# A change to a kernel

A Trainium2 kernel in raw Bass. Each change is traced through the code before it is run; then its result is given, and at the end why.

## The inputs

From the reference program:

~~~python
D_MODEL = 1024
BATCH = 1
SEQ = 512
DEPTH = 2
HEAD_DIM = 64
A_HEADS = 6
A_PAIRS = ((128, 1), (512, 4), (2048, 16))
B_HEADS = 4
B_QK_DIM = 32
B_V_DIM = 2 * B_QK_DIM
C_HEADS = 6
C_Q_LORA = 256
C_KV_LORA = 128
C_NOPE = 64
C_ROPE = 32
C_V = 64
ROPE_THETA = 10000.0
MIX_WIDTH = (A_HEADS + B_HEADS + C_HEADS) * HEAD_DIM
A_COLS = 3 * A_HEADS * HEAD_DIM
B_COLS = B_HEADS * (2 * 2 * B_QK_DIM + B_V_DIM)
C_COLS = C_Q_LORA + C_KV_LORA + C_ROPE
IN_COLS = A_COLS + B_COLS + C_COLS
NUM_BUCKETS = 32
MAX_DISTANCE = 2048
BIAS_HEADS = A_HEADS + B_HEADS
FF_DIM = -(-8 * D_MODEL // (3 * 256)) * 256
Q_BLOCK = 128
DEEPNORM_ALPHA = (2 * DEPTH) ** 0.25
DEEPNORM_BETA = (8 * DEPTH) ** -0.25
LN_EPS = 1e-5
LATENT_EPS = 1e-6
SUBLN_EPS = 1e-5
DEPTH_2 = 1
GRID_W = 64
CTX_LEN = 256
RET_HEADS = 4
RET_QK_DIM = 256
RET_V_DIM = 512
RET_CHUNK = 128
CONV_DIM = D_MODEL
CONV_WIDTH = 31
D_FF = 2816
ROPE_BASE = 10000.0
EPS = 1e-6
N_MOD = 9
RET_QK_W = RET_HEADS * RET_QK_DIM
def setup_inputs(seed=0):
    out = dict(first_inputs(seed))
    for name, value in second_inputs(seed + 1).items():
        if name != "x":
            out[name + "_2"] = value
    return out
def setup_inputs(seed=0):
    import zlib
    import numpy as np
    out = dict(_drawn_inputs(seed))
    spreads = {}
    factors = {'q_norm_g': 6.09, 'kv_norm_g': 3.589}
    for name, (base, spread) in spreads.items():
        noise = np.random.default_rng([zlib.crc32(name.encode()), seed]).standard_normal(out[name].shape)
        drawn = base * np.exp(spread * noise) if base else spread * noise
        out[name] = __import__('jax').numpy.asarray(drawn.astype(out[name].dtype))
    for name, factor in factors.items():
        out[name] = (out[name] * factor).astype(out[name].dtype)
    return out
~~~

## The kernel

This version passes the check below. Parts that the changes do not touch are left out, as marked.

~~~python
import math
from contextlib import ExitStack
import numpy as np
import concourse.bass as bass
from concourse import mybir
F32 = mybir.dt.float32
F32R = mybir.dt.float32r
ALU = mybir.AluOpType
ACT = mybir.ActivationFunctionType
ADD, SUB, MUL, MAX, MIN = ALU.add, ALU.subtract, ALU.mult, ALU.max, ALU.min
D = 1024
S = 512
SC = 256
DEPTH = 2
FF = 2816
ALPHA = (2 * DEPTH) ** 0.25
HIDDEN = [range(0, 6), range(6, 12), range(12, 17), range(17, 22)]
CONV_W = 31
HEADS = 4
NEG = 1e30
FILL_A, FILL_B, FILL_C = 2.0, 2.3, 1.9
MODS_0 = 19
MODS_F = (17, 11)
NAB = 3
LAM_INIT = [0.8 - 0.6 * math.exp(-0.3 * l) for l in range(DEPTH)]
VECS = [("bmod", 72), ("ln", 64), ("qg", 4), ("kvg", 2), ("subln", 2), ("nf1", 8), ("nmix", 8), ("nf2", 8),
        ("fin", 8), ("gn", 16), ("convw", 8 * CONV_W), ("convb", 8), ("clnw", 8), ("clnb", 8), ("decay", 8)]
VOFF = {}
NVEC = 0
# ... lines 30 to 32 left out
def cols(first, n):
    return [range(first + 128 * i, first + 128 * i + 128) for i in range(n)]
def weight_plan():
    plan = []
    def panel(key, src, layer, ks, tiles, raw=False):
        plan.append({"key": key, "src": src, "layer": layer, "ks": list(ks), "tiles": tiles, "raw": raw})
    for m in range(36):
        panel(("mod", m), "w_mod_2", 0, range(8), cols(256 * m, 2), raw=True)
    def ffn(name, gate, up, down, layer, gcol, ucol):
        for g, js in enumerate(HIDDEN):
            for j in js:
                panel((name, "gu", j), (gate, up), layer, range(8), [cols(gcol + 128 * j, 1)[0], cols(ucol + 128 * j, 1)[0]])
            for f in range(0, 8, 2):
                panel((name, "down", g, f), down, layer, js, cols(128 * f, 2))
# ... lines 47 to 53 left out
        kr = list(range(2304, 2336))
# ... lines 55 to 59 left out
        uq = []
# ... lines 61 to 97 left out
    at = 0
# ... lines 99 to 109 left out
        view = out[p["at"]:p["at"] + p["blocks"] * 16384].reshape(128, len(p["ks"]), len(p["tiles"]), 128)
# ... lines 111 to 157 left out
class Lane:
    def __init__(self, sem):
        self.sem, self.n, self.ops, self.seen = sem, 0, [], {}
    def wait(self, tokens):
        for t in tokens:
            if t is None or t == ():
                continue
            if isinstance(t, list):
                self.wait(t)
            elif self.seen.get(id(t[0]), 0) < t[1]:
                self.seen[id(t[0])] = t[1]
                self.ops.append(("wait", t[0], t[1]))
    def run(self, op, w, signal=True):
        self.wait(w)
        if not signal:
            self.ops.append(("op", op, None, 0))
            return None
        self.n += 1
        self.ops.append(("op", op, self.sem, 1))
        return (self.sem, self.n)
    def last(self):
        return (self.sem, self.n)
    def replay(self, eng):
        for o in self.ops:
            if o[0] == "wait":
                eng.wait_ge(o[1], o[2])
            elif o[2] is None:
                o[1](eng)
            else:
                o[1](eng).then_inc(o[2], o[3])
class Slot:
    def __init__(self, ap, clock):
        self.ap, self.tokens, self.taken, self.clock, self.since = ap, [], False, clock, 0
    @property
    def free(self):
        return self.tokens
    @free.setter
    def free(self, tokens):
        self.clock[0] += 1
        self.tokens, self.taken, self.since = tokens, False, self.clock[0]
class Ring:
    def __init__(self, slots, clock):
        self.slots = [x if isinstance(x, Slot) else Slot(x, clock) for x in slots]
    def next(self):
        s = min((x for x in self.slots if not x.taken), key=lambda x: x.since)
        s.taken = True
        return s
def build(nc, a, out, stop=None):
    plan, _ = weight_plan()
    base = (nc.sbuf_base + 63) // 64 * 64
    KB = 1024
    ctx = ExitStack()
    with ctx:
        def sb(name, shape, kb, dt=F32):
            return nc.alloc_sbuf_tensor_at(name, shape, dt, offset=base + int(kb * KB))
        def sem(name):
            return ctx.enter_context(nc.semaphore(name))
        PE, AC, VE, GP, SP = (Lane(sem("s_" + n)) for n in ("pe", "act", "dve", "pool", "sp"))
        clock = [0]
        banks = [ctx.enter_context(nc.psum_tensor(f"ps{i}", [128, 512], F32)) for i in range(8)]
        PB = Ring([b[:, :] for b in banks[:4]], clock)
        OB = Ring([b[:, :] for b in banks[4:]], clock)
        AB = Ring(PB.slots + OB.slots[:NAB], clock)
        ZB = Ring(OB.slots[NAB:], clock)
        def act(o, i, func, w, scale=1.0, bias=0.0, accum=None):
            if accum is None:
                return AC.run(lambda e: e.activation(o, i, func, bias=bias, scale=scale), w)
            return AC.run(lambda e: e.activation(o, i, func, bias=bias, scale=scale, accum_out=accum), w)
        def copy(L, o, i, w):
            if L is AC:
                return act(o, i, ACT.Copy, w)
            return L.run(lambda e: e.tensor_copy(o, i), w)
        def tt(o, x, y, op, w, L=VE):
            return L.run(lambda e: e.tensor_tensor(o, x, y, op), w)
        def ts(o, x, s1, op0, w, s2=None, op1=None, L=VE):
            if op1 is None:
                return L.run(lambda e: e.tensor_scalar(o, x, s1, None, op0), w)
            return L.run(lambda e: e.tensor_scalar(o, x, s1, s2, op0, op1), w)
        def stt(o, x, s, y, op0, op1, w):
            return VE.run(lambda e: e.scalar_tensor_tensor(out=o, in0=x, scalar=s, in1=y, op0=op0, op1=op1), w)
        def recip(o, i, w):
            return VE.run(lambda e: e.reciprocal(o, i), w)
        def mm(o, l, r, start, stop, w=(), signal=False):
            return PE.run(lambda e: e.matmul(o, l, r, start=start, stop=stop), w, signal)
        def mm3(o, l, r, start, stop, w=(), signal=False):
            mm(o, l[0], r[0], start, False, w)
            mm(o, l[0], r[1], False, False)
            return mm(o, l[1], r[0], False, stop, signal=signal)
        def dma(L, o, i, w, s, n):
            L.wait(w)
            L.ops.append(("op", lambda e: e.dma_start(o, i), s, 16))
            return (s, 16 * n)
        def raw(ap):
            return ap.bitcast(F32)
        def split(o, i, w):
            t = copy(AC, o[0], i, w)
            return tt(o[1], i, raw(o[0]), SUB, [t, w])
        def rounded(o, i, w, b=None):
            return copy(AC, o[0], i, w) if b is None else act(o[0], i, ACT.Identity, w, bias=b)
        def rest(o, i, w, b=None):
            return tt(o[1], i, raw(o[0]), SUB, w) if b is None else stt(o[1], i, b, raw(o[0]), ADD, SUB, w)
        def chunks(n, first, second):
            for c in range(n + 1):
                if c < n:
                    first(c)
                if c > 0:
                    second(c - 1)
        wraw = [sb(f"wraw{i}", [128, 2048], 8 * i) for i in range(2)]
        whi = [sb(f"whi{i}", [128, 2048], 16 + 8 * i, F32R) for i in range(2)]
        wlo = [sb(f"wlo{i}", [128, 2048], 32 + 8 * i, F32R) for i in range(2)]
        X = sb("X", [128, 8, 512], 48)
        A1 = (sb("A1h", [128, 8, 512], 64, F32R), sb("A1l", [128, 8, 512], 80, F32R))
# ... lines 270 to 273 left out
        R = 101.75
        def v(name, i=0, n=1):
            return vec[:, VOFF[name] + i:VOFF[name] + i + n]
        sm_at = [0]
        def sm(n=1):
            sm_at[0] += n
            assert sm_at[0] <= 416
            return small[:, sm_at[0] - n:sm_at[0]]
        s_ld = [sem(f"s_ld{i}") for i in range(12)]
        s_w = [sem(f"s_w{i}") for i in range(2)]
        hl = [Slot(None, clock), Slot(None, clock)]
        rw = [Slot(None, clock), Slot(None, clock)]
        wd = a["wstream"]
        class Panel:
            pass
        stream = [p for p in plan if not p["raw"]]
        mods = [p for p in plan if p["raw"]]
        made = []
        def w_panel(q, buf, slot, s, n):
            w = q["blocks"] * 128
            src = bass.AP(wd.tensor, q["at"], [[w, 128], [1, w]])
            p = Panel()
            p.load, p.ready = dma(SP, buf[:, 0:w], src, slot.free, s, n), None
            p.n, p.nt, p.key, p.raw, p.buf = w, len(q["tiles"]), q["key"], q["raw"], buf
            return p
        def w_load(i):
            if i >= len(stream):
                return
            p = w_panel(stream[i], wraw[i % 2], rw[i % 2], s_w[i % 2], i // 2 + 1)
            p.i = i
            made.append(p)
        def w_prep(i):
            if i >= len(made) or made[i].ready is not None:
                return
            p = made[i]
            n = p.n
            h = copy(AC, whi[i % 2][:, 0:n], wraw[i % 2][:, 0:n], [p.load, hl[i % 2].free])
            l = tt(wlo[i % 2][:, 0:n], wraw[i % 2][:, 0:n], raw(whi[i % 2][:, 0:n]), SUB, [p.load, h, hl[i % 2].free])
            rw[i % 2].free = [l]
            p.ready = l
        at = [0]
        def w_take(key):
            i = at[0]
            at[0] += 1
            assert stream[i]["key"] == key, (stream[i]["key"], key)
            w_prep(i)
            w_prep(i + 1)
            return made[i]
        def w_block(p, k, t, n=1):
            o = (k * p.nt + t) * 128
            if p.raw:
                return p.buf[:, o:o + 128 * n]
            return whi[p.i % 2][:, o:o + 128 * n], wlo[p.i % 2][:, o:o + 128 * n]
        def w_done(p, tok):
            hl[p.i % 2].free = [tok]
            w_load(p.i + 2)
        class Op:
            def __init__(self, pair, n):
                self.pair, self.n, self.tok = pair, n, [None] * 32
                self.read = []
            def at(self, k, lo=0, hi=None):
                hi = self.n if hi is None else hi
                return self.pair[0][:, k, lo:hi], self.pair[1][:, k, lo:hi]
        def product(bank, p, t, op, k0=0, w=(), cs=None):
            nk = p.n // 128 // p.nt
            o = bank.ap[:, 0:op.n] if cs is None else bank.ap[:, cs:cs + op.n]
            tok = None
            for k in range(nk):
                tok = mm3(o, w_block(p, k, t), op.at(k0 + k), k == 0, k == nk - 1,
                          [p.ready, bank.free, op.tok[k0 + k], w] if k == 0 else [op.tok[k0 + k]], k == nk - 1)
            return tok
        def product2(p, op, tiles=(0, 1), k0=0, ring=None):
            nk = p.n // 128 // p.nt
            bs = [(ring or PB).next() for _ in tiles]
            toks = [None] * len(tiles)
            for k in range(nk):
                for i, t in enumerate(tiles):
                    b = bs[i]
                    toks[i] = mm3(b.ap[:, 0:op.n], w_block(p, k, t), op.at(k0 + k), k == 0, k == nk - 1,
                                  [p.ready, b.free if k == 0 else None, op.tok[k0 + k]], k == nk - 1)
            return bs, toks
        def tokens(p, accs, op, k0, k1, cstart):
            tok = None
            for k in range(k0, k1):
                for st, b in enumerate(accs):
                    n = 128 * p.nt
                    tok = mm3(b.ap[:, 0:n], op.at(k, 128 * st, 128 * st + 128), w_block(p, k - k0, 0, p.nt),
                              k == 0, k == 7, [p.ready, b.free if k == 0 else None, op.tok[k]], k == k1 - 1)
            return tok
        nld = [0]
        def ld(o, i):
            nld[0] += 1
            return dma(GP, o, i, [], s_ld[nld[0] - 1], 1)
        w_load(0)
        s_x = [sem(f"s_x{i}") for i in range(4)]
# ... lines 369 to 371 left out
        TB = sb("TB", [128, 11, 512], R)
# ... lines 373 to 392 left out
        MOD = sm(144)
# ... lines 394 to 423 left out
        def turn_tables():
            for h in range(10):
                b = PB.next()
                tm = mm(b.ap, flip, hk[:, h, :], True, True, [t_hk, t_mats, b.free], True)
                t_tb[h] = copy(VE if h % 2 else AC, TB[:, h, :], b.ap, [tm])
                b.free = [t_tb[h]]
        TMP = None
        RS = None
        def scratch(kb, name):
            nonlocal TMP, RS
            T = sb("tmp_" + name, [128, 4, 512], kb)
            TMP = Ring([T[:, i, :] for i in range(3)], clock)
            RS = Slot(T[:, 3, :], clock)
            hand_over()
            for s in TMP.slots + [RS]:
                s.free = [fence]
        fence = []
        def hand_over():
            nonlocal fence
            fence = [PE.last(), AC.last(), VE.last(), GP.last()]
        class Stat:
            def __init__(self, n, nch, square, src, ring=None, lag=2, acc=None):
                self.lag, self.acc = lag, acc
                self.n, self.nch, self.square, self.src, self.wait = n, nch, square, src, []
                self.b = None if acc else (ring or OB).next()
                self.ta = None
            def push(self, c, tok):
                n = self.n
                if self.acc:
                    o = self.acc.ap[:, 0:n]
                    if c >= self.nch - 2:
                        q, t, src = None, tok, self.src(c)
                        if self.square:
                            q = TMP.next()
                            src = q.ap[:, 0:n]
                            t = act(src, self.src(c), ACT.Square, [tok, q.free])
                        self.wait.append((c, src, t, q))
                    elif self.square and c == 0:
                        self.ta = act(o, self.src(c), ACT.Square, [tok, self.acc.free])
                    elif self.square:
                        q = TMP.next()
                        t = act(q.ap[:, 0:n], self.src(c), ACT.Square, [tok, q.free])
                        self.ta = tt(o, o, q.ap[:, 0:n], ADD, [self.ta, t], L=GP)
                        q.free = [self.ta]
                    elif c == 0:
                        self.ta = tok
                    else:
                        self.ta = tt(o, self.src(0) if c == 1 else o, self.src(c), ADD, [self.ta, tok, self.acc.free], L=GP)
                    return
                if len(self.wait) >= self.lag:
                    self.flush(1)
                if self.square:
                    q = TMP.next()
                    ta = act(q.ap[:, 0:n], self.src(c), ACT.Square, [tok, q.free])
                    self.wait.append((c, q.ap[:, 0:n], ta, q))
                else:
                    self.wait.append((c, self.src(c), tok, None))
            def flush(self, n):
                for _ in range(n):
                    c, s_, tok, q = self.wait.pop(0)
                    self.t = mm(self.b.ap[:, 0:self.n], ones, s_, c == 0, c == self.nch - 1,
                                [self.b.free if c == 0 else None, tok, t_mats], True)
                    if q is not None:
                        q.free = [self.t]
            def done(self):
                if self.acc:
                    self.b = OB.next()
                    self.t = mm(self.b.ap[:, 0:self.n], ones, self.acc.ap[:, 0:self.n], True, False,
                                [self.b.free, self.ta, t_mats], True)
                    self.acc.free = [self.t]
                self.flush(len(self.wait))
                return self.b, self.t
        def col_sum(srcs, toks, n, lhs=None, bank=None):
            b = (bank or PB).next()
            t = None
            for i, s in enumerate(srcs):
                t = mm(b.ap[:, 0:n], ones if lhs is None else lhs, s, i == 0, i == len(srcs) - 1,
                       [b.free if i == 0 else None, toks[i], t_mats], True)
            return b, t
        def square_sum(srcs, toks, n, lhs=None, bank=None):
            b = (bank or PB).next()
            t = None
            for i, s in enumerate(srcs):
                q = TMP.next()
                ta = act(q.ap[:, 0:n], s, ACT.Square, [toks[i], q.free])
                t = mm(b.ap[:, 0:n], ones if lhs is None else lhs, q.ap[:, 0:n], i == 0, i == len(srcs) - 1,
                       [b.free if i == 0 else None, ta, t_mats], True)
                q.free = [t]
            return b, t
        def rstd(b, t, n, count, eps):
            t = act(RS.ap[:, 0:n], b.ap[:, 0:n], ACT.Ln, [t, RS.free, t_e5, t_e6], scale=1.0 / count, bias=eps)
            b.free = [t]
            return act(RS.ap[:, 0:n], RS.ap[:, 0:n], ACT.Exp, [t], scale=-0.5)
        def layer_norm(src, nch, n, toks, eps, emit, total=None, gap=None):
            cnt = 128 * nch
            if total is None:
                total = Stat(n, nch, False, lambda c: src[:, c, 0:n])
                for c in range(nch):
                    total.push(c, toks[c])
            b, t = total.done()
            if gap:
                gap(2)
            sq = Stat(n, nch, True, lambda c: src[:, c, 0:n])
            for c in range(nch):
                tc = stt(src[:, c, 0:n], b.ap[:, 0:n], -1.0 / cnt, src[:, c, 0:n], MUL, ADD, [t, toks[c]])
                sq.push(c, tc)
            b.free = [tc]
            b, t = sq.done()
            if gap:
                gap(4)
            t = rstd(b, t, n, cnt, eps)
            emit(nch, t)
            RS.free = [VE.last()]
        def rms_mod(src, op, nch, n, toks, eps, sc, sh, w=(), t_sc=None, total=None, gap=None):
            if total is None:
                total = Stat(n, nch, True, lambda c: src[:, c, 0:n])
                for c in range(nch):
                    total.push(c, toks[c])
            b, t = total.done()
            if gap:
                gap(5)
            t = rstd(b, t, n, 128 * nch, eps)
            qs, tr = {}, {}
            def first(c):
                q = qs[c] = TMP.next()
                ta = stt(q.ap[:, 0:n], src[:, c, 0:n], sc(c), RS.ap[:, 0:n], MUL, MUL, [t, t_sc, q.free])
                tr[c] = rounded(op.at(c), q.ap[:, 0:n], [ta, w], sh and sh(c))
            def second(c):
                op.tok[c] = rest(op.at(c), qs[c].ap[:, 0:n], [tr[c], w], sh and sh(c))
                qs[c].free = [op.tok[c]]
            chunks(nch, first, second)
            RS.free = [VE.last()]
        mod_made = []
        s_md = [sem(f"s_md{i}") for i in range(2)]
        mraw = [Slot(None, clock), Slot(None, clock)]
        MW = [sb(f"MW{i}", [128, 2048], T0 + 28 + 8 * i) for i in range(2)]
        MH = (sb("MWh", [128, 2048], T0 + 44, F32R), sb("MWl", [128, 2048], T0 + 52, F32R))
# ... lines 561 to 563 left out
        def mod_load():
            m = len(mod_made)
            if m < mod_limit[0]:
                mod_made.append(w_panel(mods[m], MW[m % 2], mraw[m % 2], s_md[m % 2], m // 2 + 1))
        def mod_begin(limit, guard):
            mod_limit[0] = limit
            for s_ in mraw + mrow.slots:
                s_.free = [guard]
            mod_load()
            mod_load()
# ... lines 574 to 586 left out
        def mod_prep():
            m = mod_n[0]
            if m < mod_limit[0] and m < len(mod_made) and not mod_begun[0]:
                p = mod_made[m]
                h = copy(AC, MH[0][:, :], p.buf[:, :], [p.load, mhl.free])
                p.ready = tt(MH[1][:, :], p.buf[:, :], raw(MH[0][:, :]), SUB, [h, p.load, mhl.free])
                mraw[m % 2].free = [p.ready]
        mod_begun = [False]
# ... lines 595 to 623 left out
        def mod_fill(n=4 * 36):
            for _ in range(n):
                if mod_n[0] >= mod_limit[0]:
                    break
                next(mod_gen)
            if mod_n[0] >= mod_limit[0]:
                mod_turn()
        def mod_step(more):
            m = mod_n[0]
            while mod_n[0] == m and m < mod_limit[0]:
                mod_fill(1)
            if more:
                mod_prep()
        def mod(i, c, who):
            k = 2 * (8 * i + c) + who
            return MOD[:, k:k + 1]
        def gated(p, stream, jj, silu_tmp):
# ... lines 641 to 661 left out
            yield
        def ffn(name, streams, silu_tmp, last=None, early=(), between=None, mods=0):
            for g, js in enumerate(HIDDEN):
                if g == 2 and between:
# ... lines 666 to 691 left out
        QA = sb("QA", [128, 3, 512], T0)
        KA = sb("KA", [128, 3, 512], T0 + 6)
        VA = sb("VA", [128, 4, 384], T0 + 12)
        QB = sb("QB", [128, 2, 512], T0 + 18)
        KB_ = sb("KBt", [128, 2, 512], T0 + 22)
        VB = sb("VB", [128, 4, 256], T0 + 26)
        QC = sb("QC", [96, 6, 512], T0)
        KC = [sb("KCa", [96, 3, 512], T0 + 12), sb("KCb", [96, 3, 512], 80)]
        VC = sb("VC", [128, 4, 384], 64)
        LQ = (sb("LQh", [128, 2, 512], T0 + 30, F32R), sb("LQl", [128, 2, 512], T0 + 34, F32R))
        LK = (sb("LKh", [128, 1, 512], T0 + 38, F32R), sb("LKl", [128, 1, 512], T0 + 40, F32R))
        KR = sb("KR", [128, 512], T0 + 42)
        PP = sb("PP", [128, 4, 512], T0 + 44)
        PT = sb("PT", [128, 2, 13, 128], T0 + 52)
        HA = sb("HA", [128, 3, 512], T0 + 65)
        LR = HA[:, 1:3, :]
        HSh = sb("HSh", [128, 3, 512], T0 + 18, F32R)
        HSl = [sb(f"HSl{i}", [128, 512], (T0 + 24, T0 + 71, T0 + 73)[i], F32R)[:, :] for i in range(3)]
        HID = (sb("HIDh", [128, 6, 512], T0, F32R), sb("HIDl", [128, 6, 512], T0 + 12, F32R))
        SIL = sb("SIL", [128, 2, 512], T0 + 24)
        scratch(T0 + 71, "a")
        nm, le, rl = sm(24), sm(24), sm(24)
        HC = sb("HC", [128, 8, 256], R)
        HIDC = (sb("HIDCh", [128, 6, 256], R + 8, F32R), sb("HIDCl", [128, 6, 256], R + 14, F32R))
        HIDM = (sb("HIDMh", [128, 6, 512], R + 24, F32R), sb("HIDMl", [128, 6, 512], R + 36, F32R))
# ... lines 717 to 722 left out
        def t_m(i):
            return t_mod[4 * i:4 * i + 4]
        def scaled(o, name, i, who):
            return stt(o, MODv[:, i, :, who], 1.0, v(name, 0, 8), ADD, MUL, [t_m(i), t_vec])
        def halved(o, i, who):
            return ts(o, MODv[:, i, :, who], 0.5, MUL, [t_m(i)])
        def col(ap):
            return lambda c: ap[:, c:c + 1]
        def context():
            rms_mod(HC, opC, 8, 256, [t_hc] * 8, eps6, col(m1c), lambda c: mod(0, c, 1), w=[fence], t_sc=[t1b, t_m(0)])
        def early_context():
            for jj in range(2):
                early.append(w_take((("ffn1",), "gu", jj)))
                yield from gated(early[jj], (opC, hidc, None), jj, sil)
        def gap(n):
            for i in range(n):
                if i % 3 == 2:
                    mod_fill(1)
                else:
                    next(fill, None)
# ... lines 743 to 747 left out
        def copy_out(o, i, w):
            evac_flip[0] += 1
            return copy(AC if evac_flip[0] % 2 else VE, o, i, w)
        pr = Ring([PP[:, i, :] for i in range(4)], clock)
        pt = Ring([PT[:, i, :, :] for i in range(2)], clock)
        for l in range(DEPTH):
# ... lines 754 to 757 left out
            def out_to(dst, toks, c, s, b, t):
                if s == 1.0:
                    toks[c] = copy_out(dst[:, c, :], b.ap, [t, start])
                else:
                    toks[c] = act(dst[:, c, :], b.ap, ACT.Copy, [t, start], scale=s)
                b.free = [toks[c]]
# ... lines 764 to 785 left out
            def scores(qk, i):
                qap, kap, toks = qk
                b = AB.next()
                t = mm(b.ap[:, 0:128 * (i + 1)], qap[:, 128 * i:128 * i + 128], kap[:, 0:128 * (i + 1)], True, True,
                       [b.free, toks], True)
                return b, t
# ... lines 792 to 821 left out
            def turn(q, tp, i, dst):
                b = AB.next()
                t = None
                for kt in range(i + 1):
                    src, o = q.ap[:, 128 * kt:128 * kt + 128], b.ap[:, 128 * kt:128 * kt + 128]
                    t = PE.run(lambda e, src=src, o=o: e.transpose(o, src, ident), [b.free, tp, t_mats], kt == i)
                q.free = [t]
                o = dst.ap[:, i:4 * i + 1:3, :]
                te = copy_out(o, b.ap[:, 0:128 * (i + 1)].rearrange("p (k n) -> p k n", n=128), [t, dst.free])
                b.free = [te]
                return te
# ... lines 833 to 885 left out
            opQ, opK = Op(LQ, 512), Op(LK, 512)
            shared = {}
            def tile(p, i, op, every):
                nk = p.n // 128 // p.nt
                b = AB.next()
                t = None
                for k in range(nk):
                    t = mm3(b.ap, w_block(p, k, i), op.at(k), k == 0, k == nk - 1,
                            [p.ready, b.free if k == 0 else None, op.tok[k]], k == nk - 1)
                    if k % every == every - 1 and k < nk - 1:
                        yield
                shared["b"], shared["t"] = b, t
            def rest_of_projections():
                t_lr = [None] * 2
                p = w_take(("cq",))
                st = Stat(512, 2, True, lambda c: LR[:, c, :], AB)
                for i in range(2):
                    yield from tile(p, i, opA1, 2)
                    yield
                    b = shared["b"]
                    t_lr[i] = copy(AC, LR[:, i, :], b.ap, [shared["t"], start])
                    b.free = [t_lr[i]]
                    st.push(i, t_lr[i])
                    yield
                w_done(p, shared["t"])
                p = w_take(("ckv",))
                yield from tile(p, 1, opA1, 2)
                yield
                b, t = shared["b"], shared["t"]
                rms_mod(LR, opQ, 2, 512, t_lr, eps6, lambda c: v("qg", 2 * l + c), None, w=[start], t_sc=t_vec, total=st)
                q = TMP.next()
                ta = copy(AC, q.ap[64:96, :], b.ap[96:128, :], [t, q.free])
                tv = tt(KR[64:96, :], b.ap[64:96, :], rope[64:96, 0, :], MUL, [t, ta, t_rope, start])
                b.free = [tv]
                ta = tt(q.ap[64:96, :], q.ap[64:96, :], rope[64:96, 1, :], MUL, [ta, t_rope])
                shared["kr"] = tt(KR[64:96, :], KR[64:96, :], q.ap[64:96, :], ADD, [ta, tv])
                q.free = [shared["kr"]]
                yield
                yield from tile(p, 0, opA1, 2)
                w_done(p, shared["t"])
                yield
                b = shared["b"]
                tl = copy(AC, LR[:, 0, :], b.ap, [shared["t"], opQ.tok[0:2]])
                b.free = [tl]
                st = Stat(512, 1, True, lambda c: LR[:, c, :], AB)
                st.push(0, tl)
                yield
                dst2 = [(QB, t_qb, i, -(32 ** -0.5)) for i in range(2)] + [(KB_, t_kb, i, 1.0) for i in range(2)]
                for n in range(2):
                    p = w_take(("qkB", n))
                    for i in range(2):
                        yield from tile(p, i, opA1, 2)
                        yield
                        out_to(*dst2[2 * n + i], shared["b"], shared["t"])
                        if n == 0 and i == 0:
                            rms_mod(LR, opK, 1, 512, [tl], eps6, lambda c: v("kvg", l), None, w=[start], t_sc=t_vec, total=st)
                            shared["lr"] = opK.tok[0]
                        yield
                    w_done(p, shared["t"])
                p = w_take(("vB",))
                for s4 in range(4):
                    b = AB.next()
                    for k in range(8):
                        t = mm3(b.ap[:, 0:256], opA1.at(k, 128 * s4, 128 * s4 + 128), w_block(p, k, 0, 2), k == 0, k == 7,
                                [p.ready, b.free if k == 0 else None, opA1.tok[k]], k == 7)
                        if k == 3:
                            yield
                    yield
                    t_vb[s4] = copy_out(VB[:, s4, :], b.ap[:, 0:256], [t, start])
                    b.free = [t_vb[s4]]
                    yield
                w_done(p, t)
                shared["projected"] = t
            ha_tok = [None] * 3
            def to_ha(c, ob, t):
                ha_tok[c] = copy(AC, HA[:, c, :], ob.ap, [t, start, shared.get("lr") if c else None])
                ob.free = [ha_tok[c]]
                yield
            def to_heads(c, ob, t):
                opH.tok[5 + c] = split(opH.at(5 + c), ob.ap, [t, shared["projected"]])
                ob.free = [opH.tok[5 + c]]
                yield
            def sub_norm(c, ob, t):
# ... lines 969 to 974 left out
                yield
                tr = rstd(b, tm, 512, 64, eps5)
                q = TMP.next()
                tv = stt(q.ap, ob.ap, sbl[l], RS.ap, MUL, MUL, [tr, ta, q.free, t_sbl[l]])
                ob.free = [tv]
                RS.free = [tv]
                opH.tok[3 + c] = split(opH.at(3 + c), q.ap, [tv, shared["projected"]])
                q.free = [opH.tok[3 + c]]
            def rows(t_, h):
                r = 64 * (h % 2)
                return t_[r:r + 64, h // 2, :]
            def mrows(t_, h, m):
                r = 64 * (h % 2) + 32 * m
                return t_[r:r + 32, h // 2, :]
            over = []
            t_qc, t_kc, t_vc = [None] * 6, [None] * 6, [None] * 4
            def kcol(h):
                return KC[h // 3][:, h % 3, :]
            def third_kind():
                over.append(PE.last())
                p = w_take(("uq",))
                sc = 96 ** -0.5
                for h in range(6):
                    yield from tile(p, h, opQ, 2)
                    b, t = shared["b"], shared["t"]
                    yield
                    q, q2 = TMP.next(), TMP.next()
                    act(QC[0:64, h, :], b.ap[0:64, :], ACT.Copy, [t, over], scale=-sc)
                    ta = act(q.ap[64:96, :], b.ap[96:128, :], ACT.Copy, [t, q.free], scale=-sc)
                    tv = stt(q2.ap[64:96, :], b.ap[64:96, :], -sc, rope[64:96, 0, :], MUL, MUL, [t, ta, q2.free])
                    b.free = [tv]
                    ta = tt(q.ap[64:96, :], q.ap[64:96, :], rope[64:96, 1, :], MUL, [ta])
                    t_qc[h] = tt(QC[64:96, h, :], q.ap[64:96, :], q2.ap[64:96, :], ADD, [ta, tv, over])
                    q.free, q2.free = [t_qc[h]], [t_qc[h]]
                    yield
                w_done(p, t)
                over.append(PE.last())
                p = w_take(("ukv",))
                for hp in range(3):
                    yield from tile(p, hp, opK, 2)
                    b, t = shared["b"], shared["t"]
                    yield
                    copy(AC, kcol(2 * hp)[0:64, :], b.ap[0:64, :], [t, over])
                    ta = copy(AC, kcol(2 * hp + 1)[0:64, :], b.ap[64:128, :], [t, over])
                    b.free = [ta]
                    for h in (2 * hp, 2 * hp + 1):
                        t_kc[h] = [ta, copy(GP, kcol(h)[64:96, :], KR[64:96, :], [shared["kr"], over])]
                    yield
                for s4 in range(4):
                    b = AB.next()
                    t = mm3(b.ap[:, 0:384], opK.at(0, 128 * s4, 128 * s4 + 128), w_block(p, 0, 3, 3), True, True,
                            [p.ready, b.free, opK.tok[0]], True)
                    yield
                    t_vc[s4] = copy_out(VC[:, s4, :], b.ap[:, 0:384], [t, over])
                    b.free = [t_vc[s4]]
                    yield
                w_done(p, t)
# ... lines 1032 to 1034 left out
                def at(self, k, lo=0, hi=None):
                    return (HSh[:, k, :], HSl[k]) if k < 3 else Op.at(self, k)
            opM = Mixed(None, 512)
            opM.pair = A1
            def out_of_two():
                guard = [PE.last()]
                qs = TMP.slots[0], TMP.slots[1]
                for q in qs:
                    assert not q.taken
                    q.taken = True
                for c in range(3):
                    opM.tok[c] = split((HSh[:, c, :], HSl[c]), HA[:, c, :],
                                       [ha_tok[c], guard, qs[c - 1].free if c else None])
                yield
                for f, n in ((0, 3), (3, 3), (6, 2)):
                    p = w_take(("woAB", f))
                    tiles = list(range(n))
                    while tiles:
                        ts_ = [tiles.pop(0) for _ in range(2 if f == 0 and len(tiles) == 3 else 1)]
                        bs = [AB.next() for _ in ts_]
                        for k in range(5):
                            while k > 2 and opH.tok[k] is None:
                                yield
                            if k > 2:
                                opM.tok[k] = opH.tok[k]
                            for b, i in zip(bs, ts_):
                                t = mm3(b.ap, w_block(p, k, i), opM.at(k), k == 0, k == 4,
                                        [p.ready, b.free if k == 0 else None, opM.tok[k]], k == 4)
                                yield
                        for b, i in zip(bs, ts_):
                            ab_tok[f + i] = stt(X[:, f + i, :], X[:, f + i, :], ALPHA, b.ap, MUL, ADD, [t, x_tok[f + i]])
                            b.free = [ab_tok[f + i]]
                    w_done(p, t)
                for q in qs:
                    q.free = [t]
            class Kind:
                def __init__(self, heads, maps, vals, t_vals, table, finish, filler, per, delay):
                    self.heads, self.maps, self.vals, self.t_vals, self.table = heads, maps, vals, t_vals, table
                    self.finish, self.filler, self.per, self.delay = finish, filler, per, delay
            attend([Kind(heads=6, maps=lambda h: [(rows(QA, h), rows(KA, h), [t_qa[h // 2], t_ka[h // 2]])], vals=VA, t_vals=t_va,
                         table=lambda h: (h, t_tb[h]), finish=to_ha, filler=rest_of_projections(), per=FILL_A, delay=0),
                    Kind(heads=4, maps=lambda h: [(mrows(QB, h, m), mrows(KB_, h, m), [t_qb[h // 2], t_kb[h // 2]]) for m in range(2)],
                         vals=VB, t_vals=t_vb, table=lambda h: (6 + h, t_tb[6 + h]), finish=sub_norm, filler=third_kind(),
                         per=FILL_B, delay=1),
                    Kind(heads=6, maps=lambda h: [(QC[:, h, :], kcol(h), [t_qc[h], t_kc[h]])], vals=VC, t_vals=t_vc,
                         table=lambda h: (10, t_tb[10]), finish=to_heads, filler=out_of_two(), per=FILL_C, delay=1)])
            mod_begin((MODS_0, 36)[l], [PE.last(), AC.last(), VE.last(), GP.last()])
            xt_ = [None] * 8
            total = Stat(512, 8, False, lambda c: X[:, c, :], acc=RS)
            for f in (0, 4):
                p = w_take(("woC", f))
                for i in (0, 2):
                    bs, tb_ = product2(p, opH, (i, i + 1), 5)
                    for j in range(2):
                        b, t = bs[j], tb_[j]
                        c = f + i + j
                        xt_[c] = tt(X[:, c, :], X[:, c, :], b.ap, ADD, [t, ab_tok[c]])
                        b.free = [xt_[c]]
                        total.push(c, xt_[c])
                w_done(p, t)
            t_heads_read = t
            opN = Op(A1, 512)
            def ln_emit(g0, op, toks, read, push=None):
                qs, tr = {}, {}
                def alone(n, t):
                    for c in range(n):
                        ta = stt(X[:, c, :], X[:, c, :], v("ln", g0 + c), RS.ap, MUL, MUL, [t, t_vec])
                        toks[c] = act(X[:, c, :], X[:, c, :], ACT.Identity, [ta, t_vec], bias=v("ln", g0 + 8 + c))
                        push(c, toks[c])
                def emit(n, t):
                    def first(c):
                        q = qs[c] = TMP.next()
                        ta = stt(q.ap, X[:, c, :], v("ln", g0 + c), RS.ap, MUL, MUL, [t, t_vec, q.free])
                        tr[c] = rounded(op.at(c), q.ap, [ta, read], v("ln", g0 + 8 + c))
                    def second(c):
                        op.tok[c] = rest(op.at(c), qs[c].ap, [tr[c], read], v("ln", g0 + 8 + c))
                        qs[c].free = [op.tok[c]]
                        toks[c] = tt(X[:, c, :], raw(op.at(c)[0]), raw(op.at(c)[1]), ADD, [op.tok[c]], L=GP)
                    chunks(n, first, second)
                if op is None:
                    return alone
                return emit
# ... lines 1117 to 1125 left out
            def add_first(f, b, t, g):
                if g == 0:
                    acc_tok[f] = stt(X[:, f, :], X[:, f, :], ALPHA, b.ap, MUL, ADD, [t, acc_tok[f], opN.tok[f]])
                else:
                    acc_tok[f] = tt(X[:, f, :], X[:, f, :], b.ap, ADD, [t, acc_tok[f]])
                return acc_tok[f]
# ... lines 1132 to 1134 left out
            if l + 1 == DEPTH:
                t_hc = dma(GP, HC[:, :, :], a["ctxT"], [fence], s_hc, 1)
                t1b, t1a = scaled(m1c, "nf1", 1, 1), scaled(m1, "nf1", 1, 0)
            ffn(("ffn", l), [(opN, hid, add_first)], sil, {512: total.push}, between=context if l + 1 == DEPTH else None,
                mods=MODS_F[l])
            x_tok = [None] * 8
            if l + 1 < DEPTH:
                opA1 = Op(A1, 512)
                layer_norm(X, 8, 512, acc_tok, eps5, ln_emit(32 * l + 16, opA1, x_tok, [PE.last()]), total, mod_fill)
                mod_fill()
            else:
# ... lines 1146 to 1156 left out
        else:
# ... lines 1158 to 1188 left out
            def add_x(f, b, t, g, gain, tg):
                xa[f] = stt(X[:, f, :], b.ap, gain[:, f:f + 1], X[:, f, :], MUL, ADD, [t, xa[f], tg])
                return xa[f]
            def add_c(f, b, t, g):
                ca[f] = stt(HC[:, f, :], b.ap[:, 0:256], g1c[:, f:f + 1], HC[:, f, :], MUL, ADD, [t, ca[f], t1d])
                return ca[f]
# ... lines 1195 to 1199 left out
            UC = (sb("UCh", [128, 8, 256], R + 8, F32R), sb("UCl", [128, 8, 256], R + 16, F32R))
# ... lines 1201 to 1207 left out
            O_ = sb("O_", [128, 4, 512], 48)
            DT = sb("DT", [128, 896], R)
            DC = sb("DC", [128, 640], R + 3.5)
            YR = sb("YR", [128, 8, 512], R + 24)
            YIN = sb("YIN", [128, 2, 542], R + 40)
            CA = sb("CA", [128, 2, 512], R + 44.25)
# ... lines 1214 to 1222 left out
            XT = sb("XT", [128, 896], R + 100.25)
            RP = sb("RP", [128, 144], R + 103.75)
# ... lines 1225 to 1238 left out
            def conv_step(n):
                for _ in range(min(n, len(taps))):
                    taps.pop(0)()
# ... lines 1242 to 1253 left out
                def first():
                    st["o"] = cacc.next()
                    st["t"] = ts(st["o"].ap, y.ap[:, 0:512], v("convw", CONV_W * c), MUL, [st["t"], st["o"].free, t_vec],
                                 v("convb", c), ADD)
                def tap(k):
                    o = st["o"].ap
                    st["t"] = stt(o, y.ap[:, k:k + 512], v("convw", CONV_W * c + k), o, MUL, ADD, [st["t"]])
                def store():
                    y.free = [st["t"]]
                    t_cv[c] = dma(GP, a["scv"][:, c, :], st["o"].ap, [st["t"]], s_cv[c % 2], c // 2 + 1)
                    st["o"].free = [t_cv[c]]
# ... lines 1265 to 1268 left out
            def grid(ap):
                return ap.rearrange("p (a b) -> p a b", b=64)
            rope_t = [(RP[:, 0:8].unsqueeze(2).broadcast_to([128, 8, 64]), RP[:, 8:16].unsqueeze(2).broadcast_to([128, 8, 64])),
                      (RP[:, 16:80].unsqueeze(1).broadcast_to([128, 8, 64]), RP[:, 80:144].unsqueeze(1).broadcast_to([128, 8, 64]))]
            def rope_out(b, t, i, op, w):
                q, q2 = TMP.next(), TMP.next()
                ta = copy(AC, q.ap[0:64, :], b.ap[64:128, :], [t, q.free])
                ta = copy(AC, q.ap[64:128, :], b.ap[0:64, :], [t, q.free])
                tv = tt(grid(q2.ap), grid(b.ap), rope_t[i][0], MUL, [ta, q2.free, t_rp])
                b.free = [tv]
                ta = tt(grid(q.ap), grid(q.ap), rope_t[i][1], MUL, [ta])
                ta = tt(q.ap, q.ap, q2.ap, ADD, [ta, tv])
                op.tok[i] = split(op.at(i), q.ap, [ta, w])
                q.free, q2.free = [op.tok[i]], [ta]
# ... lines 1283 to 1290 left out
            for h in range(HEADS):
# ... lines 1292 to 1371 left out
                v_read = t
                d_read = VE.last()
                t_o = [None] * 4
                for dv in range(4):
                    t_o[dv] = copy(AC, O_[:, dv, :], accs[dv].ap, [t, o_read])
                    accs[dv].free = [t_o[dv]]
                bgate, tgate = [], []
                for i in range(2):
                    p = w_take(("rg", h, i))
                    bs, tq = product2(p, opU)
                    bgate += bs
                    tgate += tq
                    w_done(p, tgate[-1])
                    if i == 0:
                        b, t = col_sum([O_[:, c, :] for c in range(4)], t_o, 512, bank=OB)
                        t_o = [stt(O_[:, c, :], b.ap, -1.0 / 512, O_[:, c, :], MUL, ADD, [t, t_o[c]]) for c in range(4)]
                        b.free = [t_o[-1]]
                b, t = square_sum([O_[:, c, :] for c in range(4)], t_o, 512, bank=OB)
                t_sq = AC.last()
                for c in range(4):
                    q, bk = TMP.next(), bgate[c]
                    ta = act(q.ap, bk.ap, ACT.Silu, [tgate[c], q.free])
                    bk.free = [ta]
                    t_o[c] = stt(O_[:, c, :], O_[:, c, :], v("gn", 4 * h + c), q.ap, MUL, MUL, [ta, t_o[c], t_sq, t_vec])
                    q.free = [t_o[c]]
                t = rstd(b, t, 512, 512, eps6)
                tr = {}
                def first(c):
                    t_o[c] = tt(O_[:, c, :], O_[:, c, :], RS.ap, MUL, [t, t_o[c]])
                    tr[c] = rounded(opG.at(c), O_[:, c, :], [t_o[c], v_read])
                def second(c):
                    opG.tok[c] = rest(opG.at(c), O_[:, c, :], [tr[c], v_read])
                chunks(4, first, second)
                RS.free = [t_o[3]]
                o_read = [VE.last()]
                conv_tile(2 * h + 1, OB)
                conv_step(6)
                for i in range(2):
                    p = w_take(("ro", h, i))
                    bs, tb_ = product2(p, opG, (0, 1, 2, 3))
                    for k in range(4):
                        f, b, t = 4 * i + k, bs[k], tb_[k]
                        if h == 0:
                            yr_tok[f] = copy(AC, YR[:, f, :], b.ap, [t, fence])
                        else:
                            yr_tok[f] = tt(YR[:, f, :], YR[:, f, :], b.ap, ADD, [t, yr_tok[f]])
                        b.free = [yr_tok[f]]
                    w_done(p, t)
                    conv_step(6)
                g_read = t
            t_sg = [None] * 8
            gates = [(n, f) for n in ("ga", "gb") for f in range(0, 8, 2)]
            made_gates = []
            def gate_product(ring=None):
                n, f = gates.pop(0)
                p = w_take((n, f))
                bs, tb_ = product2(p, opU, ring=ring)
                w_done(p, tb_[1])
                made_gates.append((n, f, bs, tb_))
            def gate_out():
                n, f, bs, tb_ = made_gates.pop(0)
                for i in range(2):
                    b, t = bs[i], tb_[i]
                    if n == "ga":
                        q = TMP.next()
# ... lines 1437 to 1443 left out
            def gate():
                gate_product()
                gate_out()
            def gate_gap(n):
                if n == 2:
                    gate()
                else:
                    gate_product()
                    gate_product()
# ... lines 1453 to 1455 left out
            SGB = sb("SGB", [128, 8, 512], R + 40)
            CV = sb("CV", [128, 8, 512], R + 56)
            YO = (sb("YOh", [128, 8, 512], R + 72, F32R), sb("YOl", [128, 8, 512], R + 88, F32R))
            scratch(R, "d")
            s_cr = sem("s_cr")
            t_cvr = dma(GP, CV[:, :, :], a["scv"], [t_cv, fence], s_cr, 1)
            s_xr = sem("s_xr")
            t_xr = dma(GP, X[:, :, :], a["sx"], [t_spill, fence], s_xr, 1)
            opCv = Op(YO, 512)
            def conv_norm(n, t):
                tr = {}
                def first(c):
                    ta = stt(CV[:, c, :], CV[:, c, :], v("clnw", c), RS.ap, MUL, MUL, [t, t_vec])
                    ta = act(CV[:, c, :], CV[:, c, :], ACT.Silu, [ta, t_vec], bias=v("clnb", c))
                    tr[c] = rounded(opCv.at(c), CV[:, c, :], [ta, fence])
                def second(c):
                    opCv.tok[c] = rest(opCv.at(c), CV[:, c, :], [tr[c], fence])
                chunks(n, first, second)
            while len(gates) > 4:
                gate()
            total = Stat(512, 8, False, lambda c: CV[:, c, :], acc=RS)
# ... lines 1477 to 1523 left out
        def _(eng):
            SP.replay(eng)
        @block.gpsimd
        def _(eng):
            GP.replay(eng)
        @block.scalar
        def _(eng):
            AC.replay(eng)
        @block.tensor
        def _(eng):
            PE.replay(eng)
        @block.vector
        def _(eng):
            VE.replay(eng)
def lay_inputs(inputs):
    f = {k: np.asarray(x) for k, x in inputs.items()}
    def feat(x, n):
        return x.reshape(n, 128).T
    V = np.zeros((128, NVEC), np.float32)
    def put(name, cols_, at=0):
        V[:, VOFF[name] + at:VOFF[name] + at + cols_.shape[1]] = cols_
# ... lines 1545 to 1567 left out
def kernel(**inputs):
# ... lines 1569 to 1572 left out
    aps = {k: nc.dram_tensor(k, x.shape, F32, kind="ExternalInput").ap() for k, x in arrays.items()}
    aps["gd"] = nc.dram_tensor("gd", (10, 640), F32).ap()
    aps["sx"] = nc.dram_tensor("sx", (128, 8, 512), F32).ap()
    aps["scv"] = nc.dram_tensor("scv", (128, 8, 512), F32).ap()
    out = nc.dram_tensor("out", (128, 8, 512), F32, kind="ExternalOutput").ap()
# ... lines 1578 to 1582 left out
~~~

## The check

Each version is built for the chip and then run in the instruction-level simulator with its race detector on. The run must end, and the outputs must be finite and agree with the reference within bounds. A version can fail by a data race, a semaphore race, a deadlock, NaN or inf, wrong values, a read of memory that it has not written, or a refusal by the build. The simulator fills memory that was never written with NaN and refuses most reads of bytes that still belong to an earlier tile.

## Change 1, to the kernel above

~~~diff
--- before.py
+++ after.py
@@ -302,22 +302,23 @@
             p = w_panel(stream[i], wraw[i % 2], rw[i % 2], s_w[i % 2], i // 2 + 1)
             p.i = i
             made.append(p)
-        def w_prep(i):
+        def w_prep(i, L=None):
             if i >= len(made) or made[i].ready is not None:
                 return
             p = made[i]
             n = p.n
-            h = copy(AC, whi[i % 2][:, 0:n], wraw[i % 2][:, 0:n], [p.load, hl[i % 2].free])
-            l = tt(wlo[i % 2][:, 0:n], wraw[i % 2][:, 0:n], raw(whi[i % 2][:, 0:n]), SUB, [p.load, h, hl[i % 2].free])
+            h = copy(L or AC, whi[i % 2][:, 0:n], wraw[i % 2][:, 0:n], [p.load, hl[i % 2].free])
+            l = tt(wlo[i % 2][:, 0:n], wraw[i % 2][:, 0:n], raw(whi[i % 2][:, 0:n]), SUB, [p.load, h, hl[i % 2].free],
+                   L=L or VE)
             rw[i % 2].free = [l]
             p.ready = l
         at = [0]
-        def w_take(key):
+        def w_take(key, L=None):
             i = at[0]
             at[0] += 1
             assert stream[i]["key"] == key, (stream[i]["key"], key)
             w_prep(i)
-            w_prep(i + 1)
+            w_prep(i + 1, L)
             return made[i]
         def w_block(p, k, t, n=1):
             o = (k * p.nt + t) * 128
@@ -529,9 +530,9 @@
                 sq.push(c, tc)
             b.free = [tc]
             b, t = sq.done()
+            t = rstd(b, t, n, cnt, eps)
             if gap:
                 gap(4)
-            t = rstd(b, t, n, cnt, eps)
             emit(nch, t)
             RS.free = [VE.last()]
         def rms_mod(src, op, nch, n, toks, eps, sc, sh, w=(), t_sc=None, total=None, gap=None):
@@ -540,9 +541,9 @@
                 for c in range(nch):
                     total.push(c, toks[c])
             b, t = total.done()
+            t = rstd(b, t, n, 128 * nch, eps)
             if gap:
                 gap(5)
-            t = rstd(b, t, n, 128 * nch, eps)
             qs, tr = {}, {}
             def first(c):
                 q = qs[c] = TMP.next()
@@ -1018,7 +1019,7 @@
                     ta = copy(AC, kcol(2 * hp + 1)[0:64, :], b.ap[64:128, :], [t, over])
                     b.free = [ta]
                     for h in (2 * hp, 2 * hp + 1):
-                        t_kc[h] = [ta, copy(GP, kcol(h)[64:96, :], KR[64:96, :], [shared["kr"], over])]
+                        t_kc[h] = [ta, copy(GP, kcol(h)[64:96, :], KR[64:96, :], [shared["kr"], over, GP.last()])]
                     yield
                 for s4 in range(4):
                     b = AB.next()
@@ -1078,7 +1079,7 @@
                          per=FILL_B, delay=1),
                     Kind(heads=6, maps=lambda h: [(QC[:, h, :], kcol(h), [t_qc[h], t_kc[h]])], vals=VC, t_vals=t_vc,
                          table=lambda h: (10, t_tb[10]), finish=to_heads, filler=out_of_two(), per=FILL_C, delay=1)])
-            mod_begin((MODS_0, 36)[l], [PE.last(), AC.last(), VE.last(), GP.last()])
+            mod_guard = [PE.last(), AC.last(), VE.last(), GP.last()]
             xt_ = [None] * 8
             total = Stat(512, 8, False, lambda c: X[:, c, :], acc=RS)
             for f in (0, 4):
@@ -1092,6 +1093,8 @@
                         b.free = [xt_[c]]
                         total.push(c, xt_[c])
                 w_done(p, t)
+                if f == 0:
+                    mod_begin((MODS_0, 36)[l], mod_guard)
             t_heads_read = t
             opN = Op(A1, 512)
             def ln_emit(g0, op, toks, read, push=None):
@@ -1388,6 +1391,7 @@
                         b.free = [t_o[-1]]
                 b, t = square_sum([O_[:, c, :] for c in range(4)], t_o, 512, bank=OB)
                 t_sq = AC.last()
+                w_prep(at[0] + 1, GP)
                 for c in range(4):
                     q, bk = TMP.next(), bgate[c]
                     ta = act(q.ap, bk.ap, ACT.Silu, [tgate[c], q.free])
@@ -1424,7 +1428,7 @@
             made_gates = []
             def gate_product(ring=None):
                 n, f = gates.pop(0)
-                p = w_take((n, f))
+                p = w_take((n, f), None if gates else GP)
                 bs, tb_ = product2(p, opU, ring=ring)
                 w_done(p, tb_[1])
                 made_gates.append((n, f, bs, tb_))
~~~

### Trace

1. Hunks in order.
 - `w_prep` and `w_take` gain `L`; with `GP`, the hi copy into `whi[i % 2]` and the subtraction into `wlo[i % 2]` move to GpSimd.
 - `layer_norm` and `rms_mod` call `rstd` (reads bank `b`, writes `RS`, frees `b`) before `gap` rather than after.
 - The KR copies into `kcol(h)[64:96]` also wait on `GP.last()`.
 - `mod_begin` (MW0/MW1, `mraw`, `mrow`, `s_md`) moves behind the first woC panel, with its guard taken at the old place.
 - The head loop adds `w_prep(at[0] + 1, GP)`.
 - The last gate product preps its following panel on GP.

2. Names and operands of the new prep. `L or AC` and `L or VE`: `Lane` defines neither `__len__` nor `__bool__`, so a lane is truthy. `copy(GP, ...)` takes the `tensor_copy` branch; `tt(..., L=GP)` has that keyword. Operands are `wraw` (F32, SBUF), `whi` and `wlo` (F32R, SBUF). The Trainium skill's GPSIMD reference lists `tensor_copy` and elementwise work there and bars only PSUM; no PSUM appears. Does a different rounding on Pool spoil the numbers? `wlo` is `wraw - raw(whi)`, taken from the stored hi, so whichever rounding lands in hi is compensated in lo. Whether the build has a rule of its own about an F32R output from Pool is not shown.

3. Order inside one GP prep. The copy waits `[p.load, hl[i % 2].free]`; the subtraction waits `[p.load, h, hl.free]`, where `h` is the copy's own Pool token. The GPSIMD reference warns that consecutive Pool instructions are no barrier between the cores; here each core reads the partitions it wrote, and the explicit wait on `h` settles the pair regardless. `p.ready = l`, so PE, waiting on `l`, sees both halves. `rw[i % 2].free = [l]`: the next load of `wraw` waits for `l`, and `l` follows `h`, so both reads are finished before overwrite.

4. The head-loop call, with indices. Let rg 1 have stream index n. Its `w_take` makes `at[0] = n+1` and preps n+1. Its `w_done` sets `hl[n % 2].free = [tgate[-1]]` and calls `w_load(n+2)`. Then `w_prep(at[0] + 1, GP)` addresses n+2: `made` already holds it, and its `ready` is None. Its buffers have parity n % 2, those of rg 1 itself. Does PE still read them? The copy waits `hl[n % 2].free`, the last product matmul of rg 1; PE matmuls complete in program order by the TensorEngine page, so all earlier reads are finished. The load n+2 waited `rw[n % 2].free`, the subtraction of panel n. All of this holds for h = 0, 1, 2 and 3.

5. What follows that call. The next `w_take` has i = n+1: ready already; `w_prep(n+2, None)` returns because `ready` is set. So the panel is not prepped twice. `w_done` for n+1 sets the other parity and loads n+3; the next take, i = n+2, preps n+3 with AC and VE on parity (n+1) % 2, waiting the token of n+1. `conv_tile` is left out and may itself take panels, but any take goes through this same index arithmetic, and the key assert is untouched because `at[0]` is only read here.

6. Could GP stall forever? Its queue now holds prep waits on SP loads and PE tokens, in front of the `scv` stores and later loads. Every token waited for was returned by an instruction already emitted, so emission order is an order in which every lane can advance. SP's load of n+2 waits a subtraction emitted earlier. No lane waits for something emitted later. A Pool prep in front of a conv store delays it only.

7. Last gate. `gates.pop(0)` runs first; with (gb, 6) popped, `gates` is empty and `L = GP`. Panel i was prepped by the preceding take; i+1 was loaded by `w_done` of i-1, which also set its `hl` token. If i+1 is beyond the stream, the length test returns. For earlier gates `L` is None. Same buffers and waits as step 3.

8. `rstd` before `gap`. Does anything in the gap overwrite or free `RS`? `rstd` waits `RS.free`; `RS.free` is renewed only after `emit` or the chunk loop, so a user of `RS` inside the gap would have no wait against the result. `gate_gap(4)` calls `gate_product` twice: PB banks, `opU`, weights; no `RS`. Its `n == 2` arm, with `gate_out`, is reached by the first gap in `layer_norm`, still before `rstd`. The `gap` helper runs `mod_fill` and the `early_context` generator, which rests on `gated`; `gated`, `mod_parts` and `mod_turn` are left out. The printed parts give them `sil`, MW, MH and `mrow`, not `RS`, but this cannot be finished from the lines shown.

9. The bank in that move. `sq.done()` flushes every square, so `b` is complete when `rstd`'s Ln waits `t`; `b.free = [t]` is then set to the Ln token. A gap matmul that draws this bank waits for that token, so no read is overtaken. An earlier free enlarges the set from which `Ring.next` chooses. The in-place Exp waits the Ln token. The later `stt` reads wait the Exp token.

10. `mod_begin`. The loads fill MW at T0+28 to T0+44, over VB, LQ, LK and KR. The captured guard holds PE, AC, VE and GP after `attend`, exactly the old list. Is a new user of that region emitted between? The woC loop reads `opH` from k = 5, PB banks, X and the weight buffers; `total` uses `RS` in TMP's block at T0+71. None of these newly enters the loads' span. MH at T0+44 to T0+60 is written only after `p.load`, which is behind the guard.

11. Does a `mod_fill` run between old and new place with a stale limit? `w_take`, `product2`, `tt` and `total.push` do not call it. The `free` assignments to `mraw` and `mrow.slots` use an older guard than the current instruction counts, so they would lose a token only if a slot was used in the first woC panel. `mraw` is not; `mrow`'s definition is left out, and only a share of PB banks would matter. `s_md` counts are unchanged: m // 2 + 1, with previous uses covered by the AC and VE guard entries.

12. The KR copies. `GP.last()` is the preceding Pool increment, already emitted; at 0 `Lane.wait` emits nothing. This only adds order.

13. Weighing. No printed line leaves an access unordered, a slot unwritten or a wait unreachable. The riskiest new access is GP's write of `whi`/`wlo` in the head loop over the panel of rg 1, closed by `hl[p.i % 2].free = [tok]` in `w_done`. Remaining doubt lies in the hidden gap bodies, in `mrow`, and in the build's view of F32R from Pool. The forecast is a pass.

Verdict before the run: it passes the check (chance of passing: 84 in 100).

### Result

The version passed the check.

## Why change 1 passed

A near version failed with a data race:

~~~text
RaceCondition: Serialization hazard (Pool instruction with Q7 core 4 reading SBUF partitions 64-79 then Pool instruction with Q7 core 0 reading SBUF partitions 64-79): the earlier instruction is Pool instruction #30 and engine Pool is only synchronized with Pool instructions through #29 when the current instruction issues; two Q7 cores both reading, or both writing, the same 16 SBUF partitions at the same time can corrupt data and hang the Pool engine (seen on trn2 hardware). Make the Pool engine wait for the earlier instruction's completion before it issues the current one.
Earlier instruction:
[cut]
~~~

From that version to this one (the hunks that bear on the fault; 4 others are left out):

~~~diff
--- before.py
+++ after.py
@@ -899,5 +899,5 @@
             def rest_of_projections():
                 t_lr = [None] * 2
-                p = w_take(("cq",), GP)
+                p = w_take(("cq",))
                 st = Stat(512, 2, True, lambda c: LR[:, c, :], AB)
                 for i in range(2):
@@ -910,5 +910,5 @@
                     yield
                 w_done(p, shared["t"])
-                p = w_take(("ckv",), GP)
+                p = w_take(("ckv",))
                 yield from tile(p, 1, opA1, 2)
                 yield
@@ -934,5 +934,5 @@
                 dst2 = [(QB, t_qb, i, -(32 ** -0.5)) for i in range(2)] + [(KB_, t_kb, i, 1.0) for i in range(2)]
                 for n in range(2):
-                    p = w_take(("qkB", n), GP)
+                    p = w_take(("qkB", n))
                     for i in range(2):
                         yield from tile(p, i, opA1, 2)
@@ -944,5 +944,5 @@
                         yield
                     w_done(p, shared["t"])
-                p = w_take(("vB",), GP)
+                p = w_take(("vB",))
                 for s4 in range(4):
                     b = AB.next()
@@ -994,5 +994,5 @@
             def third_kind():
                 over.append(PE.last())
-                p = w_take(("uq",), GP)
+                p = w_take(("uq",))
                 sc = 96 ** -0.5
                 for h in range(6):
@@ -1011,5 +1011,5 @@
                 w_done(p, t)
                 over.append(PE.last())
-                p = w_take(("ukv",), GP)
+                p = w_take(("ukv",))
                 for hp in range(3):
                     yield from tile(p, hp, opK, 2)
@@ -1020,5 +1020,5 @@
                     b.free = [ta]
                     for h in (2 * hp, 2 * hp + 1):
-                        t_kc[h] = [ta, copy(GP, kcol(h)[64:96, :], KR[64:96, :], [shared["kr"], over])]
+                        t_kc[h] = [ta, copy(GP, kcol(h)[64:96, :], KR[64:96, :], [shared["kr"], over, GP.last()])]
                     yield
                 for s4 in range(4):
~~~

The place most easily broken was Pool's mix of start partitions. The new preps run `whi`/`wlo` over operands that start at partition 0, where core 4 serves partitions 64-79. The KR copies, `copy(GP, kcol(h)[64:96, :], KR[64:96, :], ...)`, start at 64, where core 0 serves 64-79. The deciding rule comes from the message: two Q7 cores must not both read, or both write, the same 16 partitions at one time, whatever the bytes. The GPSIMD page supplies the premise that consecutive Pool instructions do not hold the cores together.

The near version called `w_take(("ukv",), GP)`, putting a Pool prep shortly before those copies, which waited only `[shared["kr"], over]`. Its message has core 4 reading 64-79, then core 0 reading 64-79, with Pool synchronized only through #29. The pair is likely a prep's subtraction followed by a KR copy.

Here the projection preps are back on AC and VE, and each KR copy also waits `GP.last()`, so Pool completes its last counted instruction first. Either edit alone: not run. The remaining Pool preps stand in the head loop and at the last gate, where the printed Pool operands all start at partition 0. In the kernel before the change no printed Pool prep existed, and consecutive KR copies share one start.

The trace in hindsight. The forecast was right, but the trace did not see the real risk. Step 12 is true in "This only adds order." but does not say what the order is for: that wait makes Pool finish before a copy starting at partition 64, which closes the hazard the near version met. Step 3 checked cores only inside one prep, "each core reads the partitions it wrote", and never across start partitions. Step 13 named GP's write of `whi`/`wlo` over the panel of rg 1, which PE reads, as riskiest; that is closed, but the Pool core overlap was the danger. Step 8 rested on the left-out `gated`, `mod_parts` and `mod_turn`, step 11 on the left-out `mrow`, and step 5 partly on `conv_tile`. The pass settles for the build and the simulator the doubts about the gap bodies, `mrow` and F32R output from Pool; how they behave on the chip is not settled.

To carry over. When work moves to GpSimd, compare the start partitions of neighbouring Pool operands: if different Q7 cores then both read, or both write, the same 16 partitions, require a wait on the earlier Pool instruction's completion or an explicit drain, even where the bytes are disjoint.
